# A change to a kernel

A Trainium2 kernel in Tile. Each change is traced through the code before it is run; then its result is given, and at the end why.

## The inputs

From the reference program:

~~~python
D_MODEL = 1024
BATCH = 1
SEQ = 1024
DEPTH = 1
RET_HEADS = 4
RET_HEAD_DIM = 128
RET_WIDTH = RET_HEADS * RET_HEAD_DIM
RET_CHUNK = 128
ROPE_BASE = 10000.0
SGU_GROUPS = 4
SGU_GROUP_DIM = 128
SGU_WIDTH = SGU_GROUPS * SGU_GROUP_DIM
SGU_CHUNK = 128
MIX_WIDTH = RET_WIDTH + SGU_WIDTH
PROJ_WIDTH = 4 * RET_WIDTH + 2 * SGU_WIDTH
D_FF = 2816
CONV_WIDTH = 3
EPS = 1e-6
kernel_name = "hymba_style_retention_sgu_convffn"
_first_inputs = setup_inputs
_narrow_inputs = setup_inputs
_drawn_inputs = setup_inputs
def setup_inputs(seed: int = 0) -> dict:
    key = jax.random.key(seed)
    ks = jax.random.split(key, 16)
    f32 = jnp.float32
    nrm = lambda k, shape, scale: jax.random.normal(k, shape, f32) * scale
    return {
        "x": nrm(ks[0], (BATCH, SEQ, D_MODEL), 1.0),
        "mix_norm_g": 1.0 + nrm(ks[1], (DEPTH, D_MODEL), 0.01),
        "w_in": nrm(ks[2], (DEPTH, D_MODEL, PROJ_WIDTH), D_MODEL ** -0.5),
        "ret_norm_g": 1.0 + nrm(ks[3], (DEPTH, RET_WIDTH), 0.01),
        "sgu_ln_g": 1.0 + nrm(ks[4], (DEPTH, SGU_GROUPS, SGU_GROUP_DIM), 0.01),
        "sgu_ln_b": nrm(ks[5], (DEPTH, SGU_GROUPS, SGU_GROUP_DIM), 0.01),
        "sgu_w_s": nrm(ks[6], (DEPTH, SGU_GROUPS, SGU_CHUNK, SGU_CHUNK), SGU_CHUNK ** -0.5),
        "sgu_b_s": 1.0 + nrm(ks[7], (DEPTH, SGU_GROUPS, SGU_CHUNK), 0.01),
        "w_out": nrm(ks[8], (DEPTH, MIX_WIDTH, D_MODEL), MIX_WIDTH ** -0.5),
        "ffn_norm_g": 1.0 + nrm(ks[9], (DEPTH, D_MODEL), 0.01),
        "w_up": nrm(ks[10], (DEPTH, D_MODEL, 2 * D_FF), D_MODEL ** -0.5),
        "conv_w": nrm(ks[11], (DEPTH, CONV_WIDTH, 2 * D_FF), CONV_WIDTH ** -0.5),
        "conv_b": nrm(ks[12], (DEPTH, 2 * D_FF), 0.01),
        "w_down": nrm(ks[13], (DEPTH, D_FF, D_MODEL), D_FF ** -0.5),
        "final_norm_g": 1.0 + nrm(ks[14], (D_MODEL,), 0.01),
    }
def setup_inputs(seed=0):
    import zlib
    import numpy as np
    out = dict(_first_inputs(seed))
    spreads = {}
    factors = {'mix_norm_g': 5.241,
     'ret_norm_g': 8.0,
     'sgu_ln_g': 8.0,
     'sgu_ln_b': 8.0,
     'sgu_b_s': 8.0,
     'ffn_norm_g': 8.0,
     'conv_b': 8.0,
     'final_norm_g': 5.738}
    for name, (base, spread) in spreads.items():
        noise = np.random.default_rng([zlib.crc32(name.encode()), seed]).standard_normal(out[name].shape)
        drawn = base * np.exp(spread * noise) if base else spread * noise
        out[name] = __import__('jax').numpy.asarray(drawn.astype(out[name].dtype))
    for name, factor in factors.items():
        out[name] = (out[name] * factor).astype(out[name].dtype)
    return out
def setup_inputs(seed=0):
    out = dict(_narrow_inputs(seed))
    wider = {'ret_norm_g': 8.2,
     'sgu_ln_g': 11.4,
     'sgu_ln_b': 10.43,
     'sgu_b_s': 8.06,
     'ffn_norm_g': 5.55,
     'conv_b': 5.52,
     'final_norm_g': 6.42}
    for name, times in wider.items():
        mean = out[name].mean()
        out[name] = (mean + times * (out[name] - mean)).astype(out[name].dtype)
    return out
def setup_inputs(seed=0):
    import zlib
    import numpy as np
    out = dict(_drawn_inputs(seed))
    spreads = {}
    factors = {}
    for name, (base, spread) in spreads.items():
        noise = np.random.default_rng([zlib.crc32(name.encode()), seed]).standard_normal(out[name].shape)
        drawn = base * np.exp(spread * noise) if base else spread * noise
        out[name] = __import__('jax').numpy.asarray(drawn.astype(out[name].dtype))
    for name, factor in factors.items():
        out[name] = (out[name] * factor).astype(out[name].dtype)
    return out
~~~

## The kernel

This version passes the check below. Parts that the changes do not touch are left out, as marked.

~~~python
import math
from contextlib import ExitStack
import numpy as np
import concourse.bass as bass
import concourse.tile as tile
from concourse import mybir
from concourse._compat import with_exitstack
F32 = mybir.dt.float32
F32R = mybir.dt.float32r
AF = mybir.ActivationFunctionType
ALU = mybir.AluOpType
P = 128
D = 1024
S = 1024
KT = D // P
NCH = S // P
NH = 4
NG = 4
FF = 2816
FT = FF // P
HALF = 512
EPS = 1e-6
PAIR = (P, 2, HALF)
CHUNKS = [(0, 6), (6, 12), (12, 18), (18, 22)]
def host_constants():
    f = np.float32
    half = P // 2
    inv = np.power(10000.0, -np.arange(half) / half).astype(f)
    ang = (np.arange(S, dtype=f)[:, None] * inv[None, :]).astype(f)
    cos, sin = np.cos(ang).astype(f), np.sin(ang).astype(f)
    cosT = np.concatenate([cos.T, cos.T], 0)
    sinT = np.concatenate([sin.T, -sin.T], 0)
    lg = np.log(f(1.0) - np.power(f(2.0), f(-5.0) - np.arange(NH, dtype=f))).astype(f)
    pos = np.arange(P, dtype=f)
    diff = pos[None, :] - pos[:, None]
    scale = f(P ** -0.5)
    dm = np.where(diff[None] >= 0, np.exp(lg[:, None, None] * np.maximum(diff, f(0))[None]), f(0)).astype(f)
    maskT = (dm * scale).transpose(1, 0, 2)
    kdec = (np.exp(lg[:, None] * (f(P) - f(1) - pos)[None]).astype(f) * scale).T
    qdec = np.exp(lg[:, None] * (pos + f(1))[None]).astype(f)
    cdec = np.exp(lg * f(P)).astype(f)
    tri = (pos[:, None] <= pos[None, :]).astype(f)
    return {
        "mq": np.ascontiguousarray(np.stack([maskT, np.broadcast_to(qdec[None], (P, NH, P))], 2).astype(f)),
        "rope": np.ascontiguousarray(np.stack([cosT, sinT], 1).astype(f)),
        "kdec": np.ascontiguousarray(kdec.astype(f)),
        "tri": tri,
        "ident": np.eye(P, dtype=f),
        "cdec": [float(c) for c in cdec],
    }
HC = host_constants()
VEC = {"g1": (0, 8), "g2": (8, 8), "gf": (16, 8), "gr": (24, 4), "lng": (28, 4), "kdec": (32, 4), "cw": (36, 132), "cb": (168, 44)}
NVEC = 212
@with_exitstack
def decoder_layer(ctx, tc, io, out):
    nc = tc.nc
    cp = ctx.enter_context(tc.tile_pool(name="cp", bufs=1))
    up = ctx.enter_context(tc.tile_pool(name="up", bufs=38))
    hp = ctx.enter_context(tc.tile_pool(name="hp", bufs=4))
    wp = ctx.enter_context(tc.tile_pool(name="wp", bufs=3))
    sp = ctx.enter_context(tc.tile_pool(name="sp", bufs=2))
    pp = ctx.enter_context(tc.tile_pool(name="pp", bufs=4, space=bass.MemoryType.PSUM))
    dp = ctx.enter_context(tc.tile_pool(name="dp", bufs=1, space=bass.MemoryType.DRAM))
    def U(name, dt=F32, shape=(P, 1024)):
        return up.tile(list(shape), dt, tag="u", name=name)
    def H(name, shape=(P, 512)):
        return hp.tile(list(shape), F32, tag="h", name=name)
    def A(name):
        return pp.tile([P, HALF], F32, tag="acc", name=name, bufs=5)
    def M(name, shape=(P, 512)):
        return pp.tile(list(shape), F32, tag="sm", name=name, bufs=3)
    def W(name):
        return wp.tile([P, 8, P], F32, tag="w", name=name, bufs=4)
    vec = cp.tile([P, NVEC], F32, name="vec")
    ident = cp.tile([P, P], F32, name="ident")
    ones = cp.tile([P, P], F32, name="ones")
    tri = cp.tile([P, P], F32, name="tri")
    epst = cp.tile([P, 1], F32, name="epst")
    mhalf = cp.tile([P, 8], F32, name="mhalf")
    rc1 = cp.tile([P, 8], F32, name="rc1")
    def V(key, j=None):
        o, n = VEC[key]
        return vec[:, o:o + n] if j is None else vec[:, o + j:o + j + 1]
    hs = lambda t, h: t[:, h * HALF:(h + 1) * HALF]
    cut = lambda n: slice(n * P, (n + 1) * P)
    def split_w(src, name, tile=None, eng=None):
        n = src.shape[1]
        if tile:
            wh, wl = tile(name + "h"), tile(name + "l")
        else:
            wh = wp.tile([P, 8, P], F32R, tag="wh", name=name + "h")
            wl = wp.tile([P, 8, P], F32R, tag="wl", name=name + "l")
        nc.scalar.activation(wh[:, :n], src, AF.Copy)
        (eng or nc.vector).tensor_tensor(wl[:, :n], src, wh[:, :n].bitcast(F32), ALU.subtract)
        return wh, wl
    def load_w(src, name, n=KT, tile=None):
        w = W(name)
        nc.sync.dma_start(w[:, :n], src)
        return split_w(w[:, :n], name, tile)
    def split(src, name):
        h, l = U(name + "h", F32R, src.shape), U(name + "l", F32R, src.shape)
        nc.scalar.activation(h, src, AF.Copy)
        nc.vector.tensor_tensor(l, src, h.bitcast(F32), ALU.subtract)
        return h, l
    def mm(ps, w, r):
        wh, wl = w
        n = len(r)
        for k in range(n):
            rh, rl = r[k]
            for t, (a, b) in enumerate(((wh, rh), (wh, rl), (wl, rh))):
                a = a[k] if isinstance(a, list) else a[:, k]
                nc.tensor.matmul(ps, a, b, start=(k == 0 and t == 0), stop=(k == n - 1 and t == 2))
    def product(ps, w, r, start):
        wh, wl = w
        n = len(r)
        todo = [(wh, k, b) for k in range(n) for b in r[k]] + [(wl, k, r[k][0]) for k in range(n)]
        for i, (a, k, b) in enumerate(todo):
            nc.tensor.matmul(ps, a[:, k], b, start=(start and i == 0), stop=(i == 3 * n - 1), skip_group_check=not start)
    def UW(name):
        return U(name, F32, (P, 8, P))
    class Unit:
        def __init__(u, ws, R, name, tile=W, kh=4):
            u.wa, u.wb = ws
            u.kh = kh
            u.a = [u.wa[:, o:o + kh] for o in (0, kh)] if not isinstance(u.wa, list) else u.wa
            u.R, u.name, u.tile = R, name, tile
        def sub(u, o, a, b, op=ALU.subtract, eng=None):
            (eng or nc.vector).tensor_tensor(o, a, b, op)
        def prep(u, src, key, eng=None):
            h, l = split_w(src, u.name + key, eng=eng)
            return [(h[:, o:o + u.kh], l[:, o:o + u.kh]) for o in range(0, src.shape[1], u.kh)]
        def prep_a(u, eng=None):
            u.La = u.prep(u.wa, "a", eng)
        def sums_s(u, eng=None):
            k = u.kh
            u.s = s = u.tile(u.name + "s")[:, :2 * k]
            u.sub(s[:, :k], u.wb[:, :k], u.wb[:, k:], ALU.add, eng)
            u.sub(s[:, k:], s[:, :k], u.a[0], eng=eng)
        def split_s(u):
            u.Ls = u.prep(u.s, "b")
        def prep_s(u):
            u.sums_s()
            u.split_s()
        def sums_t(u, eng=None):
            k = u.kh
            u.t = t = u.tile(u.name + "t")[:, :2 * k]
            u.sub(t[:, k:], u.a[1], u.s[:, k:], eng=eng)
            u.sub(t[:, :k], u.a[0], u.wb[:, :k], eng=eng)
        def split_t(u):
            u.Lt = u.prep(u.t, "c")
        def prep_t(u):
            u.sums_t()
            u.split_t()
        def prep_b(u):
            u.Lb = u.prep(u.wb[:, u.kh:], "d")[0]
        def m1(u, bank=A):
            u.X = bank(u.name + "X")
            product(u.X, u.La[0], u.R["R11"], True)
        def n1(u):
            u.s1 = H(u.name + "p1")
            nc.scalar.activation(u.s1, u.X, AF.Copy)
        def m2(u):
            u.Z = A(u.name + "Z")
            product(u.Z, u.La[1], u.R["R21"], True)
        def n2(u):
            u.ra = U(u.name + "ra")
            u.sub(hs(u.ra, 0), u.Z, u.s1, ALU.add)
        def m5(u):
            u.Y = A(u.name + "Y")
            product(u.Y, u.Ls[0], u.R["T1"], True)
        def n5(u):
            u.s5 = H(u.name + "p5")
            nc.scalar.activation(u.s5, u.Y, AF.Copy)
        def m6(u):
            product(u.X, u.Ls[1], u.R["T2"], False)
        def n6(u):
            u.s6 = H(u.name + "p6")
            nc.scalar.activation(u.s6, u.X, AF.Copy)
        def m3(u):
            product(u.Y, u.Lt[1], u.R["R22"], False)
        def n3(u):
            u.sub(hs(u.ra, 1), u.Y, u.s6, ALU.add)
        def m7(u):
            product(u.X, u.Lt[0], u.R["T3"], False)
        def n7(u):
            u.rb = U(u.name + "rb")
            u.sub(hs(u.rb, 1), u.X, u.s5, ALU.add)
        def m4(u):
            product(u.X, u.Lb, u.R["T4"], False)
        def n4(u):
            nc.scalar.activation(hs(u.rb, 0), u.X, AF.Copy)
        def p(u, i, *k):
            getattr(u, f"m{i}")(*k)
            getattr(u, f"n{i}")()
    def load_pair(srcs, name, tile=W):
        ws = [tile(f"{name}w{j}")[:, :src.shape[1]] for j, src in enumerate(srcs)]
        for w, src in zip(ws, srcs):
            nc.sync.dma_start(w, src)
        return ws
    def finish(u):
        u.prep_s()
        u.p(5)
        u.p(6)
        u.prep_t()
        u.p(3)
        u.p(7)
        u.prep_b()
        u.p(4)
        return u.ra, u.rb
    def unit(srcs, R, name):
        u = Unit(load_pair(srcs, name), R, name)
        u.prep_a()
        u.p(1)
        u.p(2)
        return finish(u)
    def block(R, key, parts):
        R[key] = []
        for j, p in enumerate(parts):
            h, l = split(p, f"{key}{j}")
            R[key] += [(h[:, m], l[:, m]) for m in range(p.shape[1])]
    def sub2(eng, o, a, b):
        for j in range(2):
            eng.tensor_tensor(o[j], a[j], b[j], ALU.subtract)
    def both(us, *names):
        for n in names:
            for u in us:
                u.p(n) if isinstance(n, int) else getattr(u, n)()
# ... lines 228 to 230 left out
    raw = [[U(f"x{half}{j}", F32, PAIR) for j in range(4)] for half in range(2)]
# ... lines 232 to 235 left out
    with tc.manual_schedule(engines={mybir.EngineType.SP}):
        def ldx(half, j):
            nc.sync.dma_start(raw[half][j], io["xT"][:, 2 * j:2 * j + 2, half * HALF:(half + 1) * HALF])
# ... lines 239 to 253 left out
    R = {k: [] for k in ("R11", "R21", "T1", "T2", "R22", "T3", "T4")}
    def hi_lo(key, t, j=None):
        h, l = [U(f"{key}{len(R[key])}{i}", F32R, PAIR) for i in "hl"]
        if j is None:
            nc.scalar.activation(h, t, AF.Copy)
            nc.vector.tensor_tensor(l, t, h.bitcast(F32), ALU.subtract)
        else:
            for m in range(2):
                nc.scalar.activation(h[:, m], t[:, m], AF.Identity, scale=V("g1", 2 * j + m))
            for m in range(2):
                nc.vector.scalar_tensor_tensor(l[:, m], t[:, m], V("g1", 2 * j + m), h[:, m].bitcast(F32), ALU.mult, ALU.subtract)
        R[key] += [(h[:, m], l[:, m]) for m in range(2)]
    def gain(t, j, pool):
        for m in range(2):
            if pool:
                nc.gpsimd.tensor_scalar(t[:, m], t[:, m], V("g1", 2 * j + m), None, ALU.mult)
            else:
                nc.scalar.activation(t[:, m], t[:, m], AF.Identity, scale=V("g1", 2 * j + m))
    a0, b0 = us = [Unit([wk, wq], R, "A0"), Unit([wv, wg], R, "B0", UW)]
    g0 = Unit([wsv, None], R, "G0")
    def split_a(u, j):
        h, l = split_w(u.a[j], f"{u.name}a{j}")
        u.La += [(h, l)]
    def sub(o, a, b):
        nc.vector.tensor_tensor(o, a, b, ALU.subtract)
    xn = []
    ss1 = sp.tile([P, 8], F32, tag="ss", name="ss1")
    def load_xn(a, b):
        for n in range(a, b):
            xn.append(U(f"xn{n}"))
            nc.sync.dma_start(xn[n], io["xN"][:, n])
    def squares(a, b):
        for n in range(a, b):
            nc.scalar.activation(xn[n], xn[n], AF.Square, accum_out=ss1[:, n:n + 1])
    with tc.manual_schedule(engines={mybir.EngineType.PE, mybir.EngineType.DVE, mybir.EngineType.Activation}):
# ... lines 289 to 373 left out
    def rstd_columns(ss, width, name):
        n = ss.shape[1]
        ms = sp.tile([P, 8], F32, tag="ms", name=name + "ms")
        nc.vector.tensor_scalar(ms[:, :n], ss, 1.0 / width, EPS, ALU.mult, ALU.add)
        rc = sp.tile([P, 8], F32, tag="rc", name=name + "rc")
        nc.gpsimd.tensor_tensor(rc[:, :n], ms[:, :n], mhalf[:, :n], ALU.pow)
        return rc
# ... lines 381 to 385 left out
    for half in range(2):
        ps = M(f"r1bc{half}")
# ... lines 388 to 391 left out
    mixd = dp.tile([P, 8, S], F32, name="mixd")
    chunks = lambda t: t.rearrange("p (n c) -> p n c", c=P)
    def rotate(t, b):
        nc.vector.tensor_tensor(b[0:64], t[64:128], rope[1][64:128], ALU.mult)
        nc.vector.tensor_tensor(b[64:128], t[0:64], rope[1][0:64], ALU.mult)
        nc.vector.tensor_tensor(t, t, rope[0], ALU.mult)
        nc.gpsimd.tensor_tensor(t, t, b, ALU.add)
    def small4(name, f, n=4):
        ps = M(name, (P, 4, P))
        for j in range(n):
            f(ps[:, j], j)
        return ps
    def mixed(half):
        cols = slice(half * HALF, (half + 1) * HALF)
        rows = [(0, 2), (4, 6), (2, 3), (6, 7)]
        ld = [U(f"mr{half}{a}", F32, (P, b - a, HALF)) for a, b in rows]
        for t, (a, b) in zip(ld, rows):
            nc.sync.dma_start(t, mixd[:, a:b, cols])
        res = []
        for t, (a, b) in zip(ld, rows):
            hi, lo = split(t, f"mx{half}{a}")
            res += [(hi[:, m], lo[:, m]) for m in range(b - a)]
        return res
    MIX = [0, 1, 4, 5, 2, 6, 3, 7]
    for h in range(NH):
        hc = sp.tile([P, 4, P], F32, tag="hc", name=f"hc{h}")
# ... lines 418 to 422 left out
        for half in range(2):
            pk = small4(f"pk{h}{half}", lambda o, j: nc.tensor.transpose(o, kT[:, cut(half * 4 + j)], ident))
            nc.scalar.activation(kn[:, half * 4:half * 4 + 4], pk, AF.Identity, scale=V("kdec", h))
        for half in range(2):
# ... lines 427 to 433 left out
        for half in range(2):
# ... lines 435 to 445 left out
        ss = sp.tile([P, 8], F32, tag="ss", name=f"oss{h}")
        def attend(n):
            def f(o, j):
                nc.tensor.matmul(o, sT[:, n + j], v[:, n + j], start=True, stop=(n + j == 0))
                if n + j:
                    nc.tensor.matmul(o, qd[:, n + j], st[:, n + j - 1], start=False, stop=True)
            return f
        pos = [small4(f"po{h}{half}", attend(half * 4)) for half in range(2)]
        for half, po in enumerate(pos):
# ... lines 455 to 461 left out
            nc.vector.scalar_tensor_tensor(hs(sg, half), pt.rearrange("p a b -> p (a b)"), V("gr", h), hs(sg, half), ALU.mult, ALU.mult)
# ... lines 463 to 465 left out
        ws, cb = hc[:, 2], hc[:, 3]
        nc.sync.dma_start(ws, io["wsT"][:, g])
        nc.gpsimd.tensor_tensor(ws, ws, tri, ALU.mult)
        lb = sp.tile([P, P], F32, tag="lb", name=f"lb{g}", bufs=1)
# ... lines 470 to 472 left out
        nc.tensor.matmul(pc, lb, ws, start=True, stop=True)
# ... lines 474 to 487 left out
        bst = sp.tile([P, 8, 6], F32, tag="bst", name=f"bst{g}")
        mv = sp.tile([P, 8, 2], F32, tag="mv", name=f"mv{g}")
# ... lines 490 to 500 left out
        for half in range(2):
# ... lines 502 to 506 left out
    class Norm:
        def __init__(u, parts, name):
            u.parts, u.name, u.n = parts, name, parts[0].shape[1]
        def columns(u):
            nb = u.n // P
            pc = M(u.name + "pc", (P, nb))
            for j in range(nb):
                for i, t in enumerate(u.parts):
                    nc.tensor.matmul(pc[:, j:j + 1], t[:, cut(j)], ones[:, :1], start=(i == 0), stop=(i == len(u.parts) - 1))
            rc = sp.tile([P, 8], F32, tag="rc", name=u.name + "rc")
            nc.scalar.activation(rc[:, :nb], pc, AF.Sqrt, scale=1.0 / D, bias=epst)
            nc.vector.reciprocal(rc[:, :nb], rc[:, :nb])
            u.dg = H(u.name + "dg")[:, :u.n].rearrange("p (a b) -> p a b", b=P)
            nc.vector.tensor_tensor(u.dg, ident.unsqueeze(1).to_broadcast([P, nb, P]), rc[:, :nb].unsqueeze(2).to_broadcast([P, nb, P]), ALU.mult)
        def spread(u):
            u.rs = M(u.name)[:, :u.n]
            nc.tensor.matmul(u.rs, ones, u.dg, start=True, stop=True)
            return u.rs
    x2d = dp.tile([P, 8, S], F32, name="x2d")
    direct.append(split(u, "mx7"))
    for half in range(2):
        mx[half] += [tuple(hs(t, half) for t in d) for d in direct]
    R = {}
# ... lines 530 to 532 left out
    KEEP = (0, 1, 4, 5, 6, 7)
    ORDER = [6, 7, 4, 5, 2, 3]
    Ur = lambda name: U(name, F32R, (P, 8, P))
    class Out:
        def __init__(u, th, n):
            u.th, u.n, u.cols = th, n, slice(th * HALF, (th + 1) * HALF)
            u.w = wo.pop(n) if n in wo else load_w(io["w_out"][:, n], f"wo{th}{n}", tile=Ur if th == 0 and n in KEEP[2:] else None)
            if th == 0 and n in KEEP:
                wo[n] = u.w
            if n % 2 == 0:
                t = U(f"xr{th}{n}", F32, PAIR)
                nc.sync.dma_start(t, io["xT"][:, n:n + 2, u.cols])
                xr[th][n // 2] = t
        def product(u):
            u.ps = A(f"po{u.th}{u.n}")
            mm(u.ps, [[t[:, k] for k in MIX] for t in u.w], mx[u.th])
        def residual(u):
            u.y = xr[u.th][u.n // 2][:, u.n % 2]
            nc.vector.tensor_tensor(u.y, u.ps, u.y, ALU.add)
            if u.n % 2:
                nc.sync.dma_start(x2d[:, u.n - 1:u.n + 1, u.cols], xr[u.th][u.n // 2])
        def square(u):
            u.sq = sqs[u.th] if u.n == 0 else H(f"xq{u.th}{u.n}")
            nc.scalar.activation(u.sq, u.y, AF.Square)
        def add(u):
            if u.n:
                nc.vector.tensor_tensor(sqs[u.th], sqs[u.th], u.sq, ALU.add)
        def all(u):
            for f in (u.product, u.residual, u.square, u.add):
                f()
    def prescaled(th):
        return [U(f"nx{th}{j}", F32, PAIR) for j in range(4)]
    def prescale(nx, th, n):
        nc.scalar.activation(nx[n // 2][:, n % 2], xr[th][n // 2][:, n % 2], AF.Identity, scale=V("g2", n))
    def scale(eng, t, rs):
        eng.tensor_tensor(t, t, rs.unsqueeze(1).to_broadcast(list(PAIR)), ALU.mult)
    for th, n in [(0, 0), (0, 1), (1, 0), (1, 1)]:
# ... lines 570 to 575 left out
    with tc.manual_schedule(engines={mybir.EngineType.PE}):
        Out(1, ORDER[0]).all()
        nr = Norm([sqs[0]], "r20")
        nr.columns()
        Out(1, ORDER[1]).all()
        rs = nr.spread()
# ... lines 582 to 602 left out
    with tc.manual_schedule(engines={mybir.EngineType.PE, mybir.EngineType.DVE}):
        u0.p(1)
        u0.p(2)
        nr = Norm([sqs[1]], "r21")
        nr.columns()
        u1.p(1)
        rs = nr.spread()
# ... lines 610 to 638 left out
    gd = dp.tile([P, FT, S], F32, name="gd")
    def taps(r, i):
        t = U(f"cv{i}")
        nc.scalar.activation(t, r, AF.Identity, scale=V("cw", 88 + i), bias=V("cb", i))
        nc.vector.scalar_tensor_tensor(t[:, 1:], r[:, :S - 1], V("cw", 44 + i), t[:, 1:], ALU.mult, ALU.add)
        nc.vector.scalar_tensor_tensor(t[:, 2:], r[:, :S - 2], V("cw", i), t[:, 2:], ALU.mult, ALU.add)
        return t
    BLOCKS = ["R11", "R21", "T1", "T2", "R22", "T3", "T4"]
    class Chunk:
        def __init__(u, lo):
            u.lo, u.R = lo, {}
            u.raw = [[U(f"gr{lo}{th}{f}", F32, PAIR) for f in range(2)] for th in range(2)]
            u.rest = [U(f"ge{lo}{th}", F32, PAIR) for th in range(2)]
        def load(u, th):
            cols = slice(th * HALF, (th + 1) * HALF)
            for f in range(2):
                k = u.lo + 3 * f
                nc.sync.dma_start(u.raw[th][f], gd[:, k:k + 2, cols])
                nc.sync.dma_start(u.rest[th][:, f], gd[:, k + 2, cols])
        def parts(u, th, f):
            return u.raw[th][f], u.rest[th][:, f]
        def sub(u, o, a, b):
            for x, y, z in zip(u.parts(*o), u.parts(*a), u.parts(*b)):
                nc.gpsimd.tensor_tensor(x, y, z, ALU.subtract)
        def split(u, key, th, f):
            h, l, e = [U(f"g{u.lo}{key}{i}", F32R, PAIR) for i in "hle"]
            for x, hx, lx in zip(u.parts(th, f), (h, e[:, 0]), (l, e[:, 1])):
                nc.scalar.activation(hx, x, AF.Copy)
                nc.vector.tensor_tensor(lx, x, hx.bitcast(F32), ALU.subtract)
            u.R[key] = [(h[:, 0], l[:, 0]), (h[:, 1], l[:, 1]), (e[:, 0], e[:, 1])]
        def block(u, i):
            s = {2: ((0, 0), (1, 0), (0, 0)), 3: ((0, 0), (1, 1), (0, 0)), 5: ((1, 0), (1, 1), (1, 0)), 6: ((0, 1), (0, 1), (0, 0))}
            if i in s:
                u.sub(*s[i])
            u.split(BLOCKS[i], *[(0, 0), (0, 1), (0, 0), (0, 0), (1, 1), (1, 0), (0, 1)][i])
    td = dp.tile([P, 2, 3, S], F32, name="td")
    def sums(k):
        a, b = [U(f"ts{k}{i}", F32, (P, 2, HALF)) for i in range(2)]
        nc.sync.dma_start(a, gd[:, k].rearrange("p (a b) -> p a b", b=HALF))
        nc.sync.dma_start(b, gd[:, 3 + k].rearrange("p (a b) -> p a b", b=HALF))
        for o, x, y in ((a[:, 0], a[:, 1], a[:, 0]), (a[:, 1], b[:, 1], a[:, 1]), (b[:, 1], b[:, 1], a[:, 0]), (b[:, 0], b[:, 0], b[:, 1])):
            nc.gpsimd.tensor_tensor(o, x, y, ALU.subtract)
        for j, t in enumerate((a, b)):
            nc.sync.dma_start(td[:, j, k].rearrange("p (a b) -> p a b", b=HALF), t)
    class Stored:
        def __init__(u):
            u.R, u.t = {}, {}
        def load(u, i):
            src, k, half = [(gd, 0, 0), (gd, 3, 0), (td[:, 0], 0, 0), (td[:, 1], 0, 1), (gd, 3, 1), (td[:, 0], 0, 1), (td[:, 1], 0, 0)][i]
            l, e = u.t[i] = [U(f"g0{i}{x}", F32R, PAIR) for x in "le"]
            cols = slice(half * HALF, half * HALF + HALF)
            nc.sync.dma_start(l.bitcast(F32), src[:, k:k + 2, cols])
            nc.sync.dma_start(e.bitcast(F32)[:, 1], src[:, k + 2, cols])
        def block(u, i):
            l, e = u.t[i]
            h = U(f"g0{i}h", F32R, PAIR)
            for hx, lx in ((h, l), (e[:, 0], e[:, 1])):
                x = lx.bitcast(F32)
                nc.scalar.activation(hx, x, AF.Copy)
                nc.vector.tensor_tensor(lx, x, hx.bitcast(F32), ALU.subtract)
            u.R[BLOCKS[i]] = [(h[:, 0], l[:, 0]), (h[:, 1], l[:, 1]), (e[:, 0], e[:, 1])]
    class Down(Unit):
        def __init__(u, c, n):
            u.c, u.n = c, n
            lo = CHUNKS[c][0]
            name = f"d{c}{n}"
            super().__init__(load_pair([io["w_down"][:, j, lo:lo + 6] for j in (n, n + 1)], name), chunk[c].R, name, W, 3)
            u.prep_a()
        def acc(u, i, half, src, eng=None):
            o = hs(x2[u.n + i], half)
            (eng or nc.vector).tensor_tensor(o, src, o, ALU.add)
        def copy(u, key, src):
            t = H(u.name + key)
            nc.scalar.activation(t, src, AF.Copy)
            return t
        def n1(u):
            u.acc(0, 0, u.copy("p1", u.X), nc.gpsimd)
        def n2(u):
            u.acc(0, 0, u.Z)
        def n5(u):
            u.acc(1, 1, u.copy("p5", u.Y), nc.gpsimd)
        def n6(u):
            u.acc(0, 1, u.copy("p6", u.X), nc.gpsimd)
        def n3(u):
            u.acc(0, 1, u.Y)
        def n7(u):
            u.acc(1, 1, u.X)
        def n4(u):
            u.acc(1, 0, u.X)
    x2 = [None] * 8
    chunk = [None] * len(CHUNKS)
    def pair(u, ahead):
        ahead(0)
        u.p(1)
        ahead(1)
        u.p(2)
        u.sums_s(nc.gpsimd if isinstance(u, Down) else None)
        u.split_s()
        ahead(2)
        u.p(5)
        ahead(3)
        u.p(6)
        u.sums_t()
        u.split_t()
        ahead(4)
        u.p(3)
        u.prep_b()
        ahead(5)
        u.p(7)
        ahead(6)
        u.p(4)
    def conv(ra, rb, i):
        a = taps(ra, i)
        nc.scalar.activation(a, a, AF.Silu)
        b = taps(rb, FT + i)
        (nc.gpsimd if i < 2 else nc.vector).tensor_tensor(a, a, b, ALU.mult)
        nc.sync.dma_start(gd[:, i], a)
    class Up(Unit):
        def __init__(u, i):
            u.i = i
            super().__init__(load_pair([io["w_up"][:, j] for j in (i, FT + i)], f"u{i}"), R, f"u{i}")
            u.prep_a()
    def start(c):
        chunk[c] = Chunk(CHUNKS[c][0])
        for th in range(2):
            chunk[c].load(th)
    def load_x2(n):
        for j in range(n, n + 2):
            x2[j] = U(f"x2{j}")
            nc.sync.dma_start(x2[j], x2d[:, j])
    def last_chunk():
        lo, hi = CHUNKS[-1]
        gs = [[], []]
        for th in range(2):
            for f in range(2):
                l, h = [U(f"g{i}{th}{f}", F32R, PAIR) for i in "lh"]
                x = l.bitcast(F32)
                nc.sync.dma_start(x, gd[:, lo + 2 * f:lo + 2 * f + 2, th * HALF:(th + 1) * HALF])
                nc.scalar.activation(h, x, AF.Copy)
                nc.vector.tensor_tensor(l, x, h.bitcast(F32), ALU.subtract)
                gs[th] += [(h[:, m], l[:, m]) for m in range(2)]
        return gs
    for i, (ra, rb) in enumerate(early):
        conv(ra, rb, i)
    conv(*finish(u2), 2)
    for i in range(3, FT - 1):
        conv(*unit([io["w_up"][:, i], io["w_up"][:, FT + i]], R, f"u{i}"), i)
        if 9 <= i < 12:
            sums(i - 9)
    todo = [(-1, 6)] + [(c, n) for c in range(3) for n in range(0, 8, 2)]
    chunk[0], gs = Stored(), None
    cur = Up(FT - 1)
    for j in range(2):
        chunk[0].load(j)
    for k, (c, n) in enumerate(todo):
        edge = n == 6 and c < 2
        if edge and c >= 0:
            start(c + 1)
        nxt = None
        def ahead(j):
            nonlocal nxt, gs
            if c < 0:
                if 1 <= j < 6:
                    chunk[0].load(j + 1)
                if j:
                    chunk[0].block(j - 1)
            elif edge:
                chunk[c + 1].block(j)
            if j == 5 and k + 1 < len(todo):
                nxt = Down(*todo[k + 1])
            if j == 6 and k < 4:
                load_x2(todo[k + 1][1])
            if j == 0 and k + 1 == len(todo):
                gs = last_chunk()
        pair(cur, ahead)
        if c < 0:
            chunk[0].block(6)
            conv(cur.ra, cur.rb, FT - 1)
        cur = nxt
    lo, hi = CHUNKS[3]
    nk = hi - lo
    ws = []
    for n in range(8):
        w = W(f"wd{n}")
        nc.sync.dma_start(w[:, :nk], io["w_down"][:, n, lo:hi])
        wr = U(f"wdr{n}", F32R, (P, 2, nk, P))
        nc.scalar.activation(wr[:, 0], w[:, :nk], AF.Copy)
        nc.vector.tensor_tensor(wr[:, 1], w[:, :nk], wr[:, 0].bitcast(F32), ALU.subtract)
        ws.append((wr[:, 0], wr[:, 1]))
    class Block:
        def __init__(u, b0, nb):
            u.blk, u.nb, u.q = slice(b0, b0 + nb), nb, 1024 // nb
            u.key = b0
            u.sq = H(f"sq3{b0}")[:, :nb]
            u.ys, u.last = [], None
        def tile(u, n):
            ps = A(f"pd{n}{u.key}")[:, :u.nb]
            th, o = divmod(u.blk.start, HALF)
            mm(ps, ws[n], [(a[:, o:o + u.nb], b[:, o:o + u.nb]) for a, b in gs[th]])
            if n % u.q == 0:
                u.ys.append(U(f"y{u.key}{n}", F32, (P, u.q, u.nb)))
            y = x2[n][:, u.blk]
            nc.vector.tensor_tensor(y, ps, y, ALU.add)
            u.add()
            u.last = u.sq if n == 0 else H(f"x3q{u.key}{n}")[:, :u.nb]
            nc.scalar.activation(u.last, y, AF.Square)
            nc.scalar.activation(u.ys[-1][:, n % u.q], y, AF.Identity, scale=V("gf", n))
        def add(u):
            if u.last not in (None, u.sq):
                nc.vector.tensor_tensor(u.sq, u.sq, u.last, ALU.add)
        def norm(u):
            u.nr = Norm([u.sq, u.last], f"r3{u.key}")
            u.nr.columns()
        def store(u, m, a=0, b=None):
            b = b or u.q
            y = u.ys[m][:, a:b]
            nc.vector.tensor_tensor(y, y, u.nr.rs.unsqueeze(1).to_broadcast([P, b - a, u.nb]), ALU.mult)
            nc.sync.dma_start(out[:, m * u.q + a:m * u.q + b, u.blk], y)
    with tc.manual_schedule(engines={mybir.EngineType.PE, mybir.EngineType.DVE, mybir.EngineType.Activation}):
        prev = None
        for b0, nb in ((0, 512), (512, 256), (768, 256)):
            u = Block(b0, nb)
            for n in range(8):
                u.tile(n)
                if prev:
                    todo = prev.todo
                    for f in todo.pop(n, []):
                        f()
            u.todo = {2: [u.norm], 4: [lambda u=u: u.nr.spread()]}
            for m in range(len(u.ys)):
                u.todo[4 + m] = u.todo.get(4 + m, []) + [lambda u=u, m=m: u.store(m)]
            prev = u
        prev.nr = Norm([u.sq, u.last], f"r3{u.key}")
        prev.nr.columns()
        prev.nr.spread()
        for m in range(2):
            for h in (0, 2):
                prev.store(m, h, h + 2)
def kernel(**inputs):
    import concourse.bacc as bacc
    from concourse.bass_utils import run_bass_kernel_spmd
    a = {k: np.asarray(v) for k, v in inputs.items()}
    c = np.ascontiguousarray
    def cols(w, kt):
        j = w.shape[1] // P
        return c(w.reshape(kt, P, j, P).transpose(1, 2, 0, 3))
    def per_part(v):
        return v.reshape(-1, P).T
    x = a["x"][0]
    vec = np.concatenate([
        per_part(a["mix_norm_g"][0]), per_part(a["ffn_norm_g"][0]), per_part(a["final_norm_g"]),
        per_part(a["ret_norm_g"][0]), per_part(a["sgu_ln_g"][0]), HC["kdec"],
        per_part(a["conv_w"][0]), per_part(a["conv_b"][0])], axis=1)
    arrays = {
        "xT": c(x.T.reshape(KT, P, S).transpose(1, 0, 2)),
        "xN": c(x.reshape(NCH, P, D).transpose(1, 0, 2)),
        "w_in": cols(a["w_in"][0], KT),
        "w_out": cols(a["w_out"][0], KT),
        "w_up": cols(a["w_up"][0], KT),
        "w_down": cols(a["w_down"][0], FT),
        "vec": c(vec),
        "wsT": c(a["sgu_w_s"][0].transpose(2, 0, 1)),
        "lnb": c(a["sgu_ln_b"][0]),
        "bs": c(a["sgu_b_s"][0]),
        **{k: HC[k] for k in ("rope", "mq", "tri", "ident")},
    }
    nc = bacc.Bacc("TRN2", target_bir_lowering=False, num_devices=1)
    io = {k: nc.dram_tensor(f"in_{k}", v.shape, F32, kind="ExternalInput").ap() for k, v in arrays.items()}
    out = nc.dram_tensor("out_0", (P, KT, S), F32, kind="ExternalOutput").ap()
    with tile.TileContext(nc, schedule_with_timeline_sim=True) as tc:
        decoder_layer(tc, io, out)
    r = run_bass_kernel_spmd(nc, [{f"in_{k}": v for k, v in arrays.items()}], core_ids=[0])
    o = r.results[0]["out_0"]
    return c(o.transpose(2, 1, 0).reshape(1, S, D))
~~~

## The check

Each version is built for the chip and then run in the instruction-level simulator with its race detector on. The run must end, and the outputs must be finite and agree with the reference within bounds. A version can fail by a data race, a semaphore race, a deadlock, NaN or inf, wrong values, a read of memory that it has not written, or a refusal by the build. The simulator fills memory that was never written with NaN and refuses most reads of bytes that still belong to an earlier tile. Tile gives a tile its slot at its first write; tiles of one tag take their slots in the order in which the code first writes them, while other ready work may be reordered; a deadlock over slots is found when the kernel is built.

## Change 1, to the kernel above

~~~diff
--- before.py
+++ after.py
@@ -21,7 +21,8 @@
 HALF = 512
 EPS = 1e-6
 PAIR = (P, 2, HALF)
-CHUNKS = [(0, 6), (6, 12), (12, 18), (18, 22)]
+KH = FT // 2
+NB = 4 * KH
 def host_constants():
     f = np.float32
     half = P // 2
@@ -636,103 +637,103 @@
     block(R, "T4", r21)
     both(us, "prep_b", 4)
     early = [(u.ra, u.rb) for u in us]
-    gd = dp.tile([P, FT, S], F32, name="gd")
+    BLK = {k: i for i, k in enumerate(("R11", "R21", "R22", "T1", "T3", "T4", "T2"))}
+    gb = dp.tile([P, 7, KH, HALF], F32, name="gb")
+    sd = dp.tile([P, 2, NB, P], F32, name="sd")
+    halves = lambda t: t.rearrange("p (a b) -> p a b", b=HALF)
     def taps(r, i):
         t = U(f"cv{i}")
         nc.scalar.activation(t, r, AF.Identity, scale=V("cw", 88 + i), bias=V("cb", i))
         nc.vector.scalar_tensor_tensor(t[:, 1:], r[:, :S - 1], V("cw", 44 + i), t[:, 1:], ALU.mult, ALU.add)
         nc.vector.scalar_tensor_tensor(t[:, 2:], r[:, :S - 2], V("cw", i), t[:, 2:], ALU.mult, ALU.add)
         return t
-    BLOCKS = ["R11", "R21", "T1", "T2", "R22", "T3", "T4"]
-    class Chunk:
-        def __init__(u, lo):
-            u.lo, u.R = lo, {}
-            u.raw = [[U(f"gr{lo}{th}{f}", F32, PAIR) for f in range(2)] for th in range(2)]
-            u.rest = [U(f"ge{lo}{th}", F32, PAIR) for th in range(2)]
-        def load(u, th):
-            cols = slice(th * HALF, (th + 1) * HALF)
-            for f in range(2):
-                k = u.lo + 3 * f
-                nc.sync.dma_start(u.raw[th][f], gd[:, k:k + 2, cols])
-                nc.sync.dma_start(u.rest[th][:, f], gd[:, k + 2, cols])
-        def parts(u, th, f):
-            return u.raw[th][f], u.rest[th][:, f]
-        def sub(u, o, a, b):
-            for x, y, z in zip(u.parts(*o), u.parts(*a), u.parts(*b)):
-                nc.gpsimd.tensor_tensor(x, y, z, ALU.subtract)
-        def split(u, key, th, f):
-            h, l, e = [U(f"g{u.lo}{key}{i}", F32R, PAIR) for i in "hle"]
-            for x, hx, lx in zip(u.parts(th, f), (h, e[:, 0]), (l, e[:, 1])):
-                nc.scalar.activation(hx, x, AF.Copy)
-                nc.vector.tensor_tensor(lx, x, hx.bitcast(F32), ALU.subtract)
-            u.R[key] = [(h[:, 0], l[:, 0]), (h[:, 1], l[:, 1]), (e[:, 0], e[:, 1])]
-        def block(u, i):
-            s = {2: ((0, 0), (1, 0), (0, 0)), 3: ((0, 0), (1, 1), (0, 0)), 5: ((1, 0), (1, 1), (1, 0)), 6: ((0, 1), (0, 1), (0, 0))}
-            if i in s:
-                u.sub(*s[i])
-            u.split(BLOCKS[i], *[(0, 0), (0, 1), (0, 0), (0, 0), (1, 1), (1, 0), (0, 1)][i])
-    td = dp.tile([P, 2, 3, S], F32, name="td")
-    def sums(k):
-        a, b = [U(f"ts{k}{i}", F32, (P, 2, HALF)) for i in range(2)]
-        nc.sync.dma_start(a, gd[:, k].rearrange("p (a b) -> p a b", b=HALF))
-        nc.sync.dma_start(b, gd[:, 3 + k].rearrange("p (a b) -> p a b", b=HALF))
-        for o, x, y in ((a[:, 0], a[:, 1], a[:, 0]), (a[:, 1], b[:, 1], a[:, 1]), (b[:, 1], b[:, 1], a[:, 0]), (b[:, 0], b[:, 0], b[:, 1])):
-            nc.gpsimd.tensor_tensor(o, x, y, ALU.subtract)
-        for j, t in enumerate((a, b)):
-            nc.sync.dma_start(td[:, j, k].rearrange("p (a b) -> p a b", b=HALF), t)
-    class Stored:
-        def __init__(u):
-            u.R, u.t = {}, {}
-        def load(u, i):
-            src, k, half = [(gd, 0, 0), (gd, 3, 0), (td[:, 0], 0, 0), (td[:, 1], 0, 1), (gd, 3, 1), (td[:, 0], 0, 1), (td[:, 1], 0, 0)][i]
-            l, e = u.t[i] = [U(f"g0{i}{x}", F32R, PAIR) for x in "le"]
-            cols = slice(half * HALF, half * HALF + HALF)
-            nc.sync.dma_start(l.bitcast(F32), src[:, k:k + 2, cols])
-            nc.sync.dma_start(e.bitcast(F32)[:, 1], src[:, k + 2, cols])
-        def block(u, i):
-            l, e = u.t[i]
-            h = U(f"g0{i}h", F32R, PAIR)
-            for hx, lx in ((h, l), (e[:, 0], e[:, 1])):
-                x = lx.bitcast(F32)
-                nc.scalar.activation(hx, x, AF.Copy)
-                nc.vector.tensor_tensor(lx, x, hx.bitcast(F32), ALU.subtract)
-            u.R[BLOCKS[i]] = [(h[:, 0], l[:, 0]), (h[:, 1], l[:, 1]), (e[:, 0], e[:, 1])]
-    class Down(Unit):
-        def __init__(u, c, n):
-            u.c, u.n = c, n
-            lo = CHUNKS[c][0]
-            name = f"d{c}{n}"
-            super().__init__(load_pair([io["w_down"][:, j, lo:lo + 6] for j in (n, n + 1)], name), chunk[c].R, name, W, 3)
+    g = {}
+    def conv(ra, rb, i):
+        a = taps(ra, i)
+        nc.scalar.activation(a, a, AF.Silu)
+        b = taps(rb, FT + i)
+        (nc.gpsimd if i < 2 else nc.vector).tensor_tensor(a, a, b, ALU.mult)
+        g[i] = halves(a)
+    def blocks_of(j):
+        e, o = g.pop(2 * j), g.pop(2 * j + 1)
+        nc.sync.dma_start(gb[:, 0, j], e[:, 0])
+        nc.sync.dma_start(gb[:, 1:3, j], o)
+        for x, y, z in ((e[:, 0], e[:, 1], e[:, 0]), (e[:, 1], o[:, 1], e[:, 1]), (o[:, 1], o[:, 1], e[:, 0]), (o[:, 0], o[:, 0], o[:, 1])):
+            nc.gpsimd.tensor_tensor(x, y, z, ALU.subtract)
+        nc.sync.dma_start(gb[:, 3:5, j], e)
+        nc.sync.dma_start(gb[:, 5:7, j], o)
+    class Up(Unit):
+        def __init__(u, i):
+            u.i = i
+            super().__init__(load_pair([io["w_up"][:, j] for j in (i, FT + i)], f"u{i}"), R, f"u{i}")
             u.prep_a()
-        def acc(u, i, half, src, eng=None):
-            o = hs(x2[u.n + i], half)
-            (eng or nc.vector).tensor_tensor(o, src, o, ALU.add)
-        def copy(u, key, src):
-            t = H(u.name + key)
-            nc.scalar.activation(t, src, AF.Copy)
-            return t
-        def n1(u):
-            u.acc(0, 0, u.copy("p1", u.X), nc.gpsimd)
-        def n2(u):
-            u.acc(0, 0, u.Z)
-        def n5(u):
-            u.acc(1, 1, u.copy("p5", u.Y), nc.gpsimd)
-        def n6(u):
-            u.acc(0, 1, u.copy("p6", u.X), nc.gpsimd)
-        def n3(u):
-            u.acc(0, 1, u.Y)
-        def n7(u):
-            u.acc(1, 1, u.X)
-        def n4(u):
-            u.acc(1, 0, u.X)
+    KEY = {1: "R11", 2: "R21", 5: "T1", 6: "T2", 7: "T3", 4: "T4", 3: "R22"}
+    SEQ = [2, 1, 5, 6, 7, 4, 3]
+    wd = io["w_down"]
+    SRC = {1: (wd[:, 0, 0],), 2: (wd[:, 0, 1],), 4: (wd[:, 1, 1],), 5: (wd[:, 1, 0], wd[:, 1, 1]),
+           6: (sd[:, 0], wd[:, 0, 0]), 7: (wd[:, 0, 0], wd[:, 1, 0]), 3: (wd[:, 0, 1], sd[:, 1])}
+    act = {i: [] for i in SEQ}
+    wts = {i: [] for i in SEQ}
+    def load_act(i, j):
+        n = min(2, KH - 2 * j)
+        src = gb[:, BLK[KEY[i]], 2 * j:2 * j + n]
+        if n == 2:
+            h, l = [U(f"g{i}{j}{x}", F32R, PAIR) for x in "hl"]
+        else:
+            e = U(f"g{i}{j}e", F32R, PAIR)
+            h, l = e[:, :1], e[:, 1:]
+        x = l.bitcast(F32)
+        nc.sync.dma_start(x, src)
+        nc.scalar.activation(h, x, AF.Copy)
+        nc.vector.tensor_tensor(l, x, h.bitcast(F32), ALU.subtract)
+        act[i] += [(h[:, m], l[:, m]) for m in range(n)]
+    def last_act(i, x):
+        e = U(f"g{i}e", F32R, PAIR)
+        nc.scalar.activation(e[:, 0], x, AF.Copy)
+        nc.vector.tensor_tensor(e[:, 1], x, e[:, 0].bitcast(F32), ALU.subtract)
+        act[i].append((e[:, 0], e[:, 1]))
+    def load_wt(i, t):
+        lo, n = 8 * t, min(8, NB - 8 * t)
+        raw = []
+        for m, src in enumerate(SRC[i]):
+            raw.append(W(f"wd{i}{t}{m}")[:, :n])
+            nc.sync.dma_start(raw[-1], src[:, lo:lo + n])
+        w = raw[0]
+        if len(raw) == 2:
+            nc.vector.tensor_tensor(w, w, raw[1], ALU.add if i == 5 else ALU.subtract)
+            if i in (5, 6):
+                nc.sync.dma_start(sd[:, i - 5, lo:lo + n], w)
+        big = t % 2 == 0 or i == 3
+        h, l = split_w(w, f"wd{i}{t}", tile=(lambda name: U(name, F32R, (P, 8, P))) if big else None)
+        wts[i] += [(h[:, m], l[:, m]) for m in range(n)]
     x2 = [None] * 8
-    chunk = [None] * len(CHUNKS)
+    def load_x2(n):
+        x2[n] = U(f"x2{n}")
+        nc.sync.dma_start(x2[n], x2d[:, n])
+    def down(ps, i, p, start, ks, stop, cols=slice(0, HALF)):
+        first = start
+        todo = [(k, s) for k in ks for s in range(2)] + [(k, 2) for k in ks]
+        for n, (k, s) in enumerate(todo):
+            w, r = wts[i][p * KH + k], act[i][k]
+            nc.tensor.matmul(ps, w[s // 2], r[s % 2][:, cols], start=first, stop=stop and n == len(todo) - 1, skip_group_check=True)
+            first = False
+    def acc(n, half, ps):
+        o = hs(x2[n], half)
+        nc.vector.tensor_tensor(o, ps, o, ALU.add)
+    PREP = {2: [(load_act, j) for j in range(5)]}
+    for i in SEQ[1:]:
+        PREP[i] = [f for j in range(6) for f in ((load_act, j), (load_wt, j))]
+        if i == 1:
+            PREP[i] = [f for f in PREP[i] if f != (load_act, 5)]
+    def prep(i, n):
+        for f, j in PREP[i][:n]:
+            f(i, j)
+        PREP[i] = PREP[i][n:]
     def pair(u, ahead):
-        ahead(0)
         u.p(1)
         ahead(1)
         u.p(2)
-        u.sums_s(nc.gpsimd if isinstance(u, Down) else None)
+        u.sums_s()
         u.split_s()
         ahead(2)
         u.p(5)
@@ -747,133 +748,109 @@
         u.p(7)
         ahead(6)
         u.p(4)
-    def conv(ra, rb, i):
-        a = taps(ra, i)
-        nc.scalar.activation(a, a, AF.Silu)
-        b = taps(rb, FT + i)
-        (nc.gpsimd if i < 2 else nc.vector).tensor_tensor(a, a, b, ALU.mult)
-        nc.sync.dma_start(gd[:, i], a)
-    class Up(Unit):
-        def __init__(u, i):
-            u.i = i
-            super().__init__(load_pair([io["w_up"][:, j] for j in (i, FT + i)], f"u{i}"), R, f"u{i}")
-            u.prep_a()
-    def start(c):
-        chunk[c] = Chunk(CHUNKS[c][0])
-        for th in range(2):
-            chunk[c].load(th)
-    def load_x2(n):
-        for j in range(n, n + 2):
-            x2[j] = U(f"x2{j}")
-            nc.sync.dma_start(x2[j], x2d[:, j])
-    def last_chunk():
-        lo, hi = CHUNKS[-1]
-        gs = [[], []]
-        for th in range(2):
-            for f in range(2):
-                l, h = [U(f"g{i}{th}{f}", F32R, PAIR) for i in "lh"]
-                x = l.bitcast(F32)
-                nc.sync.dma_start(x, gd[:, lo + 2 * f:lo + 2 * f + 2, th * HALF:(th + 1) * HALF])
-                nc.scalar.activation(h, x, AF.Copy)
-                nc.vector.tensor_tensor(l, x, h.bitcast(F32), ALU.subtract)
-                gs[th] += [(h[:, m], l[:, m]) for m in range(2)]
-        return gs
     for i, (ra, rb) in enumerate(early):
         conv(ra, rb, i)
+    blocks_of(0)
     conv(*finish(u2), 2)
     for i in range(3, FT - 1):
         conv(*unit([io["w_up"][:, i], io["w_up"][:, FT + i]], R, f"u{i}"), i)
-        if 9 <= i < 12:
-            sums(i - 9)
-    todo = [(-1, 6)] + [(c, n) for c in range(3) for n in range(0, 8, 2)]
-    chunk[0], gs = Stored(), None
-    cur = Up(FT - 1)
-    for j in range(2):
-        chunk[0].load(j)
-    for k, (c, n) in enumerate(todo):
-        edge = n == 6 and c < 2
-        if edge and c >= 0:
-            start(c + 1)
-        nxt = None
-        def ahead(j):
-            nonlocal nxt, gs
-            if c < 0:
-                if 1 <= j < 6:
-                    chunk[0].load(j + 1)
-                if j:
-                    chunk[0].block(j - 1)
-            elif edge:
-                chunk[c + 1].block(j)
-            if j == 5 and k + 1 < len(todo):
-                nxt = Down(*todo[k + 1])
-            if j == 6 and k < 4:
-                load_x2(todo[k + 1][1])
-            if j == 0 and k + 1 == len(todo):
-                gs = last_chunk()
-        pair(cur, ahead)
-        if c < 0:
-            chunk[0].block(6)
-            conv(cur.ra, cur.rb, FT - 1)
-        cur = nxt
-    lo, hi = CHUNKS[3]
-    nk = hi - lo
-    ws = []
-    for n in range(8):
-        w = W(f"wd{n}")
-        nc.sync.dma_start(w[:, :nk], io["w_down"][:, n, lo:hi])
-        wr = U(f"wdr{n}", F32R, (P, 2, nk, P))
-        nc.scalar.activation(wr[:, 0], w[:, :nk], AF.Copy)
-        nc.vector.tensor_tensor(wr[:, 1], w[:, :nk], wr[:, 0].bitcast(F32), ALU.subtract)
-        ws.append((wr[:, 0], wr[:, 1]))
+        if i % 2:
+            blocks_of(i // 2)
+    last = Up(FT - 1)
+    def ahead(j):
+        if j in (1, 2, 3, 4, 5):
+            prep(2, 1)
+        if j == 4:
+            load_wt(2, 0)
+        if j == 5:
+            load_wt(2, 1)
+        if j == 6:
+            prep(1, 1)
+    pair(last, ahead)
+    load_wt(2, 2)
+    prep(1, 1)
+    load_x2(0)
+    load_x2(2)
+    conv(last.ra, last.rb, FT - 1)
+    e, o = g[FT - 2], g[FT - 1]
+    last_act(2, o[:, 0])
+    for t in range(3, 6):
+        load_wt(2, t)
+    last1 = U("g1e", F32R, PAIR)
+    nc.scalar.activation(last1[:, 0], e[:, 0], AF.Copy)
+    nc.vector.tensor_tensor(last1[:, 1], e[:, 0], last1[:, 0].bitcast(F32), ALU.subtract)
+    blocks_of(KH - 1)
+    X = [None] * 4
+    with tc.manual_schedule(engines={mybir.EngineType.PE}):
+        Z = [M(f"dZ{p}") for p in range(3)] + [A("dZ3")]
+        for p in range(4):
+            down(Z[p], 2, p, True, range(KH - 1), False)
+            prep(1, 1)
+        for p in range(4):
+            down(Z[p], 2, p, False, [KH - 1], True)
+            if p:
+                load_x2(2 * p + 2) if p < 3 else None
+            acc(2 * p, 0, Z[p])
+        prep(1, 20)
+        act[1].append((last1[:, 0], last1[:, 1]))
+        for i, nxt in zip(SEQ[1:-1], SEQ[2:]):
+            for p in range(4):
+                prep(nxt, 3)
+                if i in (1, 6, 7, 4):
+                    if i == 1:
+                        X[p] = A(f"dX{p}")
+                        load_x2(2 * p + 1)
+                    ps = X[p]
+                else:
+                    ps = M(f"dY{i}{p}")
+                down(ps, i, p, i in (1, 5), range(KH), True)
+                for n, half in {1: [(0, 0)], 5: [(0, 1), (1, 1)], 6: [(0, 1)], 7: [(1, 1)], 4: [(1, 0)]}[i]:
+                    acc(2 * p + n, half, ps)
     class Block:
         def __init__(u, b0, nb):
-            u.blk, u.nb, u.q = slice(b0, b0 + nb), nb, 1024 // nb
-            u.key = b0
-            u.sq = H(f"sq3{b0}")[:, :nb]
-            u.ys, u.last = [], None
-        def tile(u, n):
-            ps = A(f"pd{n}{u.key}")[:, :u.nb]
-            th, o = divmod(u.blk.start, HALF)
-            mm(ps, ws[n], [(a[:, o:o + u.nb], b[:, o:o + u.nb]) for a, b in gs[th]])
-            if n % u.q == 0:
-                u.ys.append(U(f"y{u.key}{n}", F32, (P, u.q, u.nb)))
+            u.blk, u.nb, u.key, u.parts = slice(b0, b0 + nb), nb, b0, []
+        def square(u, n):
+            t = H(f"x3q{u.key}{n}")[:, :u.nb]
+            nc.scalar.activation(t, x2[n][:, u.blk], AF.Square)
+            u.parts.append(t)
+            if len(u.parts) == 3:
+                s, t, _ = u.parts
+                nc.vector.tensor_tensor(s, s, t, ALU.add)
+                del u.parts[1]
+        def norm(u):
+            u.nr = Norm(u.parts, f"r3{u.key}")
+            u.nr.columns()
+        def store(u, n):
             y = x2[n][:, u.blk]
-            nc.vector.tensor_tensor(y, ps, y, ALU.add)
-            u.add()
-            u.last = u.sq if n == 0 else H(f"x3q{u.key}{n}")[:, :u.nb]
-            nc.scalar.activation(u.last, y, AF.Square)
-            nc.scalar.activation(u.ys[-1][:, n % u.q], y, AF.Identity, scale=V("gf", n))
-        def add(u):
-            if u.last not in (None, u.sq):
-                nc.vector.tensor_tensor(u.sq, u.sq, u.last, ALU.add)
-        def norm(u):
-            u.nr = Norm([u.sq, u.last], f"r3{u.key}")
-            u.nr.columns()
-        def store(u, m, a=0, b=None):
-            b = b or u.q
-            y = u.ys[m][:, a:b]
-            nc.vector.tensor_tensor(y, y, u.nr.rs.unsqueeze(1).to_broadcast([P, b - a, u.nb]), ALU.mult)
-            nc.sync.dma_start(out[:, m * u.q + a:m * u.q + b, u.blk], y)
+            nc.vector.scalar_tensor_tensor(y, y, V("gf", n), u.nr.rs, ALU.mult, ALU.mult)
+            nc.sync.dma_start(out[:, n, u.blk], y)
     with tc.manual_schedule(engines={mybir.EngineType.PE, mybir.EngineType.DVE, mybir.EngineType.Activation}):
-        prev = None
-        for b0, nb in ((0, 512), (512, 256), (768, 256)):
-            u = Block(b0, nb)
-            for n in range(8):
-                u.tile(n)
-                if prev:
-                    todo = prev.todo
-                    for f in todo.pop(n, []):
-                        f()
-            u.todo = {2: [u.norm], 4: [lambda u=u: u.nr.spread()]}
-            for m in range(len(u.ys)):
-                u.todo[4 + m] = u.todo.get(4 + m, []) + [lambda u=u, m=m: u.store(m)]
-            prev = u
-        prev.nr = Norm([u.sq, u.last], f"r3{u.key}")
-        prev.nr.columns()
-        prev.nr.spread()
-        for m in range(2):
-            for h in (0, 2):
-                prev.store(m, h, h + 2)
+        ba, bb, bc = Block(0, HALF), Block(HALF, 256), Block(HALF + 256, 256)
+        todo = [lambda n=n: ba.square(n) for n in range(8)]
+        todo += [ba.norm, lambda: ba.nr.spread()]
+        todo += [lambda n=n: ba.store(n) for n in range(8)]
+        todo += [lambda n=n, b=b: b.square(n) for b in (bb, bc) for n in (1, 3, 5, 7)]
+        steps = 8
+        for s, b in enumerate((bb, bc)):
+            for p in range(4):
+                ps = A(f"dQ{s}{p}")[:, :256]
+                down(ps, 3, p, True, range(KH), True, slice(s * 256, s * 256 + 256))
+                y = x2[2 * p][:, b.blk]
+                nc.vector.tensor_tensor(y, ps, y, ALU.add)
+                b.square(2 * p)
+                if s and p == 1:
+                    bb.norm()
+                if s and p == 2:
+                    bb.nr.spread()
+                    for n in range(0, 8):
+                        bb.store(n)
+                k = 4 * s + p
+                for f in todo[len(todo) * k // 7:len(todo) * (k + 1) // 7]:
+                    f()
+        bc.norm()
+        bc.nr.spread()
+        for n in range(8):
+            bc.store(n)
 def kernel(**inputs):
     import concourse.bacc as bacc
     from concourse.bass_utils import run_bass_kernel_spmd
@@ -895,7 +872,7 @@
         "w_in": cols(a["w_in"][0], KT),
         "w_out": cols(a["w_out"][0], KT),
         "w_up": cols(a["w_up"][0], KT),
-        "w_down": cols(a["w_down"][0], FT),
+        "w_down": c(cols(a["w_down"][0], FT).reshape(P, 4, 2, FT // 2, 2, P).transpose(0, 2, 4, 1, 3, 5).reshape(P, 2, 2, NB, P)),
         "vec": c(vec),
         "wsT": c(a["sgu_w_s"][0].transpose(2, 0, 1)),
         "lnb": c(a["sgu_ln_b"][0]),
~~~

### Trace

1. Hunks in order.
 - Constants: `CHUNKS` goes; `KH = FT // 2` = 11 and `NB = 4 * KH` = 44 arrive.
 - Storage: DRAM `gd` and `td` become `gb` [P,7,11,512] and `sd` [P,2,44,P]. `conv` keeps `g[i]` in SBUF, and `blocks_of` forms the seven blocks.
 - `Chunk`, `Stored` and `Down` go. `load_act`, `last_act`, `load_wt`, `down`, `acc` and `prep` arrive (tags u, wh, wl, w).
 - `pair` drops `ahead(0)`. The main loop now runs products in order `SEQ`, with PSUM tags acc (5) and sm (3).
 - `Block` is rewritten: `square`, `norm`, `store`, tag h (4 slots), a `todo` list spread over 8 steps.
 - Host: `w_down` is reshaped to (P,2,2,44,P).

2. Are the blocks right? `blocks_of` subtracts in place: e0 becomes e1-e0 (T1), e1 becomes o1-e1 (T3), o1 becomes o1-T1 (T2), o0 becomes o0-T2 (T4). `gb[:, 3:5, j]` gets T1,T3 and `gb[:, 5:7, j]` gets T4,T2. `BLK` numbers them T1 3, T3 4, T4 5, T2 6. Slots 0 and 1:3 are written from e0 and o before the subtractions, an order carried by the tile dependencies. These are the removed `Chunk.block` formulas, so the indices agree.

3. Weights: the transpose (0,2,4,1,3,5) yields row-of-pair, parity of k, p, k. So `wts[i][p * KH + k]` picks output pair p and k-tile 2k or 2k+1. `SRC` gives S1 = A21+A22 to `sd[:, 0]`, S2 = `sd[:, 0]`-A11 to `sd[:, 1]`, S3 = A11-A21, S4 = A12-`sd[:, 1]`. `SEQ` traces 5 before 6 and 6 before 3, so `sd` is written before it is read.

4. Combination: X takes products 1, 6, 7, 4 with `start` true only for 1. After 1 it is added to (0,0), after 6 to (0,1), after 7 to (1,1), after 4 to (1,0). Y (product 5) goes to (0,1) and (1,1), Z to (0,0), product 3 to (0,1) inside the block loop. That matches the removed n1 to n7. A start in another bank clears nothing here, since the PSUM page of the Trainium skill limits the clear to the one bank in the written quadrants.

5. `act[1]`: `(load_act, 5)` is filtered out, j = 0..4 gives ten entries, and `last1` is appended after `prep(1, 20)`, the eleventh. For other i, j = 5 loads one k (n = min(2, 1)). `x2[4]` and `x2[6]` are loaded at p = 1 and p = 2, each before its `acc`.

6. Do the 38 u slots lock up? At the start of `pair(last, ahead)`: 28 for R plus `g[20]`, 29. R leaves four at a time. Entering the Z loop: act2 11, wts2 6, act1 2, wts1 2, `last1` 1, x2 2, that is 24. Product 1's rest and x2 bring it to 38, then 17 leave after Z. For a middle product, own 17 plus x2 8 is 25; later prep tiles may stall, but PE for product i reads only earlier-written tiles. The last, product 3, needs 11+12+8 = 31. No cycle in u.

7. wh/wl have 3 slots each. A product uses t = 1, 3, 5, released by PE steps that do not need the next product's weights. acc: `dZ3` plus four X is 5; `dQ00` takes the slot that `acc(6, 0, Z[3])` releases. Those close as well.

8. Tail: PE, DVE and Activation are in `manual_schedule`, so each keeps its written order. `len(todo)` = 8 + 2 + 8 + 8 = 26. Bounds 26k//7: 0, 3, 7, 11, 14, 18, 22, 26. Entries 18 to 21 are bb squares 1, 3, 5, 7; 22 to 25 those of bc.

9. Tag h, first trip. k = 0: `b.square(0)` writes bb0; then ba0, ba1, ba2, with add(ba0, ba1) releasing ba1. Live: bb0, ba0, ba2. k = 1: bb2 makes four. Does ba3 then lock? Its slot comes from add(ba0, ba2), which stands next on DVE and does not read ba3, so Activation merely waits. The same holds through ba6.

10. k = 2: bb4 replaces bb2, ba7 replaces ba6, then `ba.norm`: the column matmuls read ba0 and ba7 for the last time, and `dg` takes one of their slots. No trouble there. `ba.nr.spread()` then frees `dg`. k = 3: bb6 replaces bb4, live bb0 and bb6. k = 4: bc0, and stores 4 to 7 of ba.

11. k = 5 (s = 1, p = 1): `b.square(2 * p)` writes bc2; bc's parts are [bc0, bc2], no add. Live in h: bb0, bb6, bc0, bc2, all four slots. Next in the code: `if s and p == 1: bb.norm()`, which precedes `for f in todo[...]`, entries 18 to 21. Have bb's odd squares been taken? No, they run just after. So `bb.norm()` sums only rows 0, 2, 4, 6, whereas the mean needs all eight: finite but wrong scale on columns 512 to 767.

12. Does that point even get past the slots? `columns` writes `u.dg = H(...)` on DVE and needs a fifth h slot. Who could release one?
 - bb0 and bb6: still in `u.parts`. `bb.square(1)`, later in this step, traces add(bb0, bb0, bb6) on DVE, so both have an accessor after `dg`.
 - bc0 and bc2: read by add(bc0, bc0, bc2), traced by `bc.square(4)` at k = 6, also on DVE.
 A release waits for all accessors. Each of the four tiles therefore waits for a DVE instruction written after the `dg` write, and `manual_schedule` keeps DVE in that order. The `dg` write waits for a slot, the adds wait behind `dg`. That is a cycle.

13. Could an earlier h tile still be free? ba's parts and `dg` ended by k = 2, bb2 and bb4 were replaced, and no other H user runs here; `hp` has `bufs=4`. Unlike step 9, the releasing adds sit behind the waiting instruction on the same engine. The cycle stands.

14. Weighing: algebra, DRAM layout, u slots and banks check out. Two consequences follow from `bb.norm()` placed before bb's odd squares: wrong sums, and a slot cycle in tag h. The cycle holds on every schedule that honours the manual order and is met at build, before any value exists. The forecast is a deadlock over h slots; were the build to get past it, wrong values would follow.

Verdict before the run: it deadlocks (chance of passing: 3 in 100).

### Result

The version deadlocked.

~~~text
DeadlockException: Deadlock detected!
Tile r3512dg_7971 (needed by I-7972, InstTensorTensor from kernel.py::521) is waiting for a slot of tag 'h' of pool 'hp' (bufs=4); all of that tag's slots are held by x3q5120_7720, x3q5126_7872, x3q7680_7916, x3q7682_7961.
If the tiles on a line above must be live at the same time, raise bufs= for their tag or give some of them another tag.
  line 885, in kernel: with tile.TileContext(nc, schedule_with_timeline_sim=True) as tc:
~~~

## Trying a fix

Steps 11 and 12 found it: `r3512dg` is the `u.dg` of `bb.norm()`, and the holders x3q5120, x3q5126, x3q7680 and x3q7682 are bb0, bb6, bc0 and bc2. The norm must follow bb's odd squares, entries 18 to 21.

~~~diff
--- before.py
+++ after.py
@@ -839,6 +839,4 @@
                 nc.vector.tensor_tensor(y, ps, y, ALU.add)
                 b.square(2 * p)
-                if s and p == 1:
-                    bb.norm()
                 if s and p == 2:
                     bb.nr.spread()
@@ -848,4 +846,6 @@
                 for f in todo[len(todo) * k // 7:len(todo) * (k + 1) // 7]:
                     f()
+                if s and p == 1:
+                    bb.norm()
         bc.norm()
         bc.nr.spread()
~~~

At k = 5 `add(bb0, bb6)` frees bb6 for bb1, and each later add frees the next slot. The norm then sees all eight rows; the column matmuls release bb0 and bb7, so `dg` needs no later DVE instruction. At k = 6 bc4 takes a free slot, and `add(bc0, bc2)` frees another. No new tile arises. The remaining risk is wrong values or a fault earlier in the rewrite that the build stop hid. Chance of passing: 85 in 100.

The patched version passed the check.

The pass confirms that moving `bb.norm()` after the inner loop `for f in todo[...]` removes the slot cycle and that the outputs stay within bounds; the patched version was not run on a chip. It cures the fault, and with it the sum over four rows, and keeps the change whole. It gives up only the earlier place of bb's norm in the manual order. `bc.norm()` already follows all of bc's squares and needs no mending.

## Why change 1 failed

A slot is released only after every accessor of its tile: Tile's own rule, which the message does not state. Under `manual_schedule`, a releasing DVE add cannot pass a waiting DVE write. Before the change, all eight `tile` calls preceded a block's `norm`, so only column matmuls still read its squares.

The build stops while the instructions are being ordered, so no program exists and nothing reaches a chip.

The trace in hindsight. The forecast was right, by the real cause. Steps 11 and 12 decided it, and both hold.

One step is false. Step 5: "For other i, j = 5 loads one k" does not hold for i = 2, whose `PREP` is `range(5)`; its eleventh entry comes from `last_act`. The count of eleven stands. Step 1 is loose in one place: by step 8's bounds the first seven steps take all 26 entries of `todo`, and the eighth takes none.

Recounted and right: bounds 0, 3, 7, 11, 14, 18, 22, 26; and 24, 38, 25 and 31 in tag u. Step 6's 28 for R leans on left-out lines.

The second fault, bb's mean over four of eight rows, was not run as a failure; the patched version lacks it, as entries 18 to 21 now run before `bb.norm()`.

To carry over. When tiles of a rotating tag are used under a manual engine order, count at each new tile of that tag which holders still have a use that must wait for that tile's first write, through the order of the same engine or through other instructions. If all the slots are held so, the build deadlocks. Check too that a norm follows every square it must sum.
